# A change to a kernel

A Trainium2 kernel in Tile for eight cores. Each change is traced through the code before it is run; then its result is given, and at the end why.

## The inputs

From the reference program:

~~~python
D_MODEL = 2048
BATCH = 1
SEQ = 256
DEPTH = 1
N_META = 16
CHUNK = 64
MIX_WIDTH = D_MODEL
GLA_WIDTH = MIX_WIDTH // 2
POOL_WIDTH = MIX_WIDTH - GLA_WIDTH
GLA_HEADS = 4
GLA_DV = GLA_WIDTH // GLA_HEADS
GLA_DK = GLA_DV // 2
GLA_KW = GLA_HEADS * GLA_DK
GATE_RANK = 16
GATE_TAU = 16.0
POOL_WINDOWS = (2, 4, 8, 16)
POOL_GROUPS = len(POOL_WINDOWS)
POOL_GC = POOL_WIDTH // POOL_GROUPS
D_FF = 4 * D_MODEL
EPS = 1e-6
SPLIT_POINTS = (
    GLA_KW,
    2 * GLA_KW,
    2 * GLA_KW + GLA_WIDTH,
    2 * GLA_KW + 2 * GLA_WIDTH,
    2 * GLA_KW + 2 * GLA_WIDTH + GATE_RANK,
)
D_IN = 2 * GLA_KW + 2 * GLA_WIDTH + GATE_RANK + POOL_WIDTH
kernel_name = "hybrid_gla_multiscale_pool_meta"
_drawn_inputs = setup_float32
def setup_float32(seed: int = 0) -> dict:
    key = jax.random.key(0)
    ks = jax.random.split(key, 16)
    f32 = jnp.float32
    nrm = lambda k, shape, s: jax.random.normal(k, shape, f32) * s
    return {
        "x": nrm(ks[0], (BATCH, SEQ, D_MODEL), 1.0),
        "meta_tokens": nrm(ks[1], (N_META, D_MODEL), 1.0),
        "norm1_w": 1.0 + nrm(ks[2], (DEPTH, D_MODEL), 0.02),
        "w_in": nrm(ks[3], (DEPTH, D_MODEL, D_IN), D_MODEL ** -0.5),
        "gate_w2": nrm(ks[4], (DEPTH, GATE_RANK, GLA_KW), GATE_RANK ** -0.5),
        "gate_b": nrm(ks[5], (DEPTH, GLA_KW), 0.1),
        "gla_norm_w": 1.0 + nrm(ks[6], (DEPTH, GLA_DV), 0.02),
        "pool_w": nrm(ks[7], (DEPTH, POOL_GROUPS, POOL_GC, POOL_GC), POOL_GC ** -0.5),
        "pool_scale": 1.0 + nrm(ks[8], (DEPTH, POOL_WIDTH), 0.1),
        "w_out": nrm(ks[9], (DEPTH, MIX_WIDTH, D_MODEL), MIX_WIDTH ** -0.5),
        "norm2_w": 1.0 + nrm(ks[10], (DEPTH, D_MODEL), 0.02),
        "mlp_w1": nrm(ks[11], (DEPTH, D_MODEL, D_FF), D_MODEL ** -0.5),
        "mlp_w2": nrm(ks[12], (DEPTH, D_FF, D_MODEL), D_FF ** -0.5),
        "final_norm_w": 1.0 + nrm(ks[13], (D_MODEL,), 0.02),
    }
def setup_float32(seed=0):
    import zlib
    import numpy as np
    out = dict(_drawn_inputs(seed))
    spreads = {}
    factors = {'norm1_w': 3.012,
     'gate_b': 3.486,
     'gla_norm_w': 20.308,
     'norm2_w': 10.806,
     'final_norm_w': 21.343,
     'pool_scale': 3.202}
    for name, (base, spread) in spreads.items():
        noise = np.random.default_rng([zlib.crc32(name.encode()), seed]).standard_normal(out[name].shape)
        drawn = base * np.exp(spread * noise) if base else spread * noise
        out[name] = __import__('jax').numpy.asarray(drawn.astype(out[name].dtype))
    for name, factor in factors.items():
        out[name] = (out[name] * factor).astype(out[name].dtype)
    return out
def setup_inputs():
    return {k: jnp.asarray(v).astype(jnp.bfloat16) for k, v in setup_float32(0).items()}
~~~

## The kernel

This version passes the check below.

~~~python
import math
import ml_dtypes
import numpy as np
from concourse import mybir, bass
F32 = mybir.dt.float32
BF = mybir.dt.bfloat16
I32 = mybir.dt.int32
ALU = mybir.AluOpType
ACTF = mybir.ActivationFunctionType
AX = mybir.AxisListType
GROUPS = [list(range(8))]
EPS = 1e-6
D = 2048
KT = 16
def input_shard_spec():
    ax = ("core_a", "core_b", "hbm")
    head = ("core_a", "core_b")
    return {
        "gate_w2": (None, None, head),
        "gate_b": (None, head),
        "gla_norm_w": (None, "hbm"),
        "pool_w": (None, head, "hbm", None),
        "pool_scale": (None, head),
        "w_out": (None, None, ax),
        "norm2_w": (None, ax),
        "mlp_w1": (None, None, ax),
        "mlp_w2": (None, ax, None),
        "final_norm_w": (ax,),
    }
def _tables():
    ident = np.eye(128, dtype=np.float32)
    causal = (np.arange(128)[:, None] <= np.arange(128)[None, :]).astype(np.float32)
    sel8 = np.zeros((128, 16), np.float32)
    for p in range(128):
        sel8[p, p // 8] = 1.0
    common = np.concatenate([ident, causal, sel8], axis=1)
    per = np.zeros((8, 128, 258), np.float32)
    per16 = np.zeros((8, 16, 128), np.float32)
    for pid in range(8):
        w = (2, 4, 8, 16)[pid // 2]
        cur = np.zeros((128, 128), np.float32)
        prev = np.zeros((128, 128), np.float32)
        for t in range(128):
            for u in range(t - w + 1, t + 1):
                if u >= 0:
                    cur[u, t] += 1.0 / w
                else:
                    prev[128 + u, t] += 1.0 / w
            cur[t, t] -= 1.0
        per[pid, :, 0:128] = cur
        per[pid, :, 128:256] = prev
        per[pid, :, 256 + pid // 4] = 1.0
        per16[pid] = prev[112:128]
    return common.astype(ml_dtypes.bfloat16), per.astype(ml_dtypes.bfloat16), per16.astype(ml_dtypes.bfloat16)
def kernel(tc, ins, outs):
    nc = tc.nc
    x, meta, w_in = ins["x"], ins["meta_tokens"], ins["w_in"]
    out = outs[0]
    common_np, per_np, per16_np = _tables()
    c_tab = nc.inline_tensor(common_np, name="common_table")
    p_tab = nc.inline_tensor(per_np, name="core_table")
    p16_tab = nc.inline_tensor(per16_np, name="meta_table")
    from contextlib import ExitStack
    with ExitStack() as es:
        W = es.enter_context(tc.sbuf_pool(name="w", bufs=1))
        psT = es.enter_context(tc.psum_pool(name="psT", bufs=4))
        psA = es.enter_context(tc.psum_pool(name="psA", bufs=4))
        def sb(shape, dt, name, tag=None):
            return W.tile(shape, dt, name=name, tag=tag or name)
        def ptf(shape, name):
            return psT.tile(shape, F32, name=name, tag="T")
        def pt(shape, dt, name):
            return psT.tile(shape, dt, name=name, tag="T")
        def pa(shape, name):
            return psA.tile(shape, F32, name=name, tag="A")
        PIECES = [[(0, 64), (64, 64), (128, 64), (192, 64)], [(0, 64), (64, 64), (128, 64), (192, 32), (224, 32)]]
        C0 = 192
        NR = [144, 128]
        COL = [0, 144]
        poolG = [sb([128, 8, 256], BF, f"poolG{b}") for b in range(2)]
        glaG = [sb([128, 8, 130], BF, f"glaG{b}") for b in range(2)]
        hG = [sb([128, 8, 258], BF, f"hG{b}") for b in range(2)]
        rG = [[sb([128, 8, n], BF, f"rG{b}_{j}") for j, (_, n) in enumerate(PIECES[b])] for b in range(2)]
        fG = [[sb([128, 8, C0], BF, f"fGa{b}"), sb([128, 8, 260 - C0], BF, f"fGb{b}")] for b in range(2)]
        pP = [sb([128, 16, NR[b]], BF, f"pP{b}") for b in range(2)]
        rA = [sb([128, 8, NR[b]], BF, f"rA{b}") for b in range(2)]
        rB = [sb([128, 8, NR[b]], BF, f"rB{b}") for b in range(2)]
        shared = [t[:] for t in rA + rB + poolG + glaG + hG + rG[0] + rG[1] + fG[0] + fG[1]]
        cc = es.enter_context(tc.collective(replica_groups=GROUPS, shared_outs=shared, sems=24))
        es.enter_context(tc.manual_schedule())
        sems = list(cc.sems)
        def gather(dst, src):
            s = sems.pop()
            inc = cc.remote_dma_broadcast_einops(dst[:].bitcast(I32), src[:].bitcast(I32), remote_sem=s, repeat="R p f -> S p R f")
            cc.wait_inc(s, inc, acquire=[dst[:]])
        def a2a(dst, src):
            s = sems.pop()
            inc = cc.remote_dma_broadcast_einops(dst[:], src, remote_sem=s, rearrange="R p S c -> S p R c")
            cc.wait_inc(s, inc, acquire=[dst[:]])
        AHEAD = 4
        stream = []
        hold = {}
        def paced(out_, in_):
            d = nc.sync.dma_start(out=out_, in_=in_)
            if len(stream) in hold:
                tc.add_manual_dep(d.ins, hold[len(stream)].ins.name,
                                  mybir.DependencyInfo(mybir.DependencyClass.Sync, mybir.DependencyReason.DATA), reason="exchange first")
            if len(stream) >= AHEAD:
                tc.add_manual_dep(d.ins, stream[-AHEAD].ins.name,
                                  mybir.DependencyInfo(mybir.DependencyClass.Sync, mybir.DependencyReason.DATA), reason="pace")
            stream.append(d)
        ctab = sb([128, 272], BF, "ctab")
        xb = [sb([128, D], BF, f"x{b}") for b in range(2)]
        xm = sb([16, D], BF, "xm")
        xm8 = sb([128, 256], BF, "xm8")
        n1r = sb([16, 128], BF, "n1r")
        wg = sb([128, KT, 16], BF, "wg")
        win = sb([128, KT, 512], BF, "win")
        gw2 = sb([16, 128], BF, "gw2")
        gbr = sb([1, 128], BF, "gbr")
        vecs = sb([5, 128], BF, "vecs")
        ptab = sb([128, 258], BF, "ptab")
        tprev16 = sb([16, 128], BF, "ptab16")
        pw = sb([128, 256], BF, "pw")
        wv = w_in[0].rearrange("(k p) c -> p k c", p=128)
        nc.scalar.dma_start(out=ctab[:], in_=c_tab[:, :])
        for hf in range(2):
            nc.sync.dma_start(out=xb[0][:, hf * 1024:hf * 1024 + 1024], in_=x[0, 0:128, hf * 1024:hf * 1024 + 1024])
        nc.scalar.dma_start(out=n1r[:], in_=ins["norm1_w"][0, :].rearrange("(k p) -> k p", p=128))
        nc.scalar.dma_start(out=xm[:], in_=meta[:, :])
        nc.scalar.preload_act_table_set("natural_log_exp_and_others")
        pid = nc.sync.partition_id()
        col = pid * 512 + (pid + 2) // 8 * 16
        def load_win(k0, k1):
            nc.sync.dma_start(out=win[:, k0:k1, :], in_=wv[:, k0:k1, bass.ds(col, 512)])
        load_win(0, 3)
        load_win(3, 6)
        nc.sync.dma_start(out=xm8[:], in_=meta[:, :].rearrange("r (c f) -> (r c) f", f=256))
        nc.sync.dma_start(out=wg[:], in_=wv[:, :, 3072:3088])
        load_win(6, 9)
        nc.sync.dma_start(out=gw2[:], in_=ins["gate_w2"][0, :, :])
        nc.sync.dma_start(out=gbr[:], in_=ins["gate_b"][:, :])
        load_win(9, 12)
        load_win(12, 14)
        load_win(14, 16)
        nc.sync.dma_start(out=ptab[:], in_=p_tab[bass.ds(pid, 1), :, :].rearrange("a p c -> p (a c)"))
        nc.sync.dma_start(out=tprev16[:], in_=p16_tab[bass.ds(pid, 1), :, :].rearrange("a p c -> p (a c)"))
        nc.sync.dma_start(out=vecs[0:1, :], in_=ins["gla_norm_w"][:, :])
        nc.sync.dma_start(out=vecs[1:3, :], in_=ins["pool_scale"][0, :].rearrange("(a p) -> a p", p=128))
        nc.sync.dma_start(out=vecs[3:5, :], in_=ins["norm2_w"][0, :].rearrange("(a p) -> a p", p=128))
        for hf in range(2):
            nc.sync.dma_start(out=xb[1][:, hf * 1024:hf * 1024 + 1024], in_=x[0, 128:256, hf * 1024:hf * 1024 + 1024])
        nc.sync.dma_start(out=pw[:], in_=ins["pool_w"][0, 0, :, :])
        wo = sb([128, 16, 256], BF, "wo")
        wov = ins["w_out"][0].rearrange("(k p) c -> p k c", p=128)
        xr = sb([128, 2, 256], BF, "xr")
        fnw = sb([128, 256], BF, "fnw")
        fnws = sb([128, 256], F32, "fnws")
        w1 = [sb([128, KT, 256], BF, f"w1_{i}") for i in range(4)]
        w1v = ins["mlp_w1"][0].rearrange("(k p) c -> p k c", p=128)
        w2 = [sb([128, 2, D], BF, f"w2_{i}") for i in range(2)]
        w2v = ins["mlp_w2"][0].rearrange("(m p) c -> p m c", p=128)
        def load_w2(i, dst):
            for m in range(2):
                for c in range(0, D, 1024):
                    paced(dst[:, m, c:c + 1024], w2v[:, 2 * i + m, c:c + 1024])
        def load_w1(i):
            for k in range(0, KT, 4):
                paced(w1[i][:, k:k + 4], w1v[:, k:k + 4, i * 256:(i + 1) * 256])
        def load_weights(part):
            if part == 0:
                paced(xr[:], x[0].rearrange("(b p) c -> p b c", p=128)[:, :, bass.ds(pid * 256, 256)])
                for k in (0, 4, 8, 12):
                    paced(wo[:, k:k + 4], wov[:, k:k + 4])
                load_w1(0)
                load_w1(1)
            elif part == 1:
                load_w1(2)
                load_w1(3)
            elif part == 2:
                load_w2(0, w2[0])
            else:
                for i in range(1, 4):
                    load_w2(i, w2[i])
                paced(fnw[:], ins["final_norm_w"][:].partition_broadcast(128))
        zero = sb([128, 256], BF, "zero")
        nc.vector.memset(zero[:], 0.0)
        def warm(n, into=None):
            ps = pt([128, 256], F32, "warm")[:] if into is None else into
            for _ in range(n):
                nc.tensor.matmul(ps, zero[:, 0:128], zero[:, 0:ps.shape[1]], start=True, stop=True)
        onesf = sb([128, 128], F32, "onesf")
        nc.gpsimd.memset(onesf[:], 1.0)
        onesb = sb([128, 272], BF, "onesb")
        nc.gpsimd.memset(onesb[:], 1.0)
        epsb = {}
        for n_ in (256, D):
            epsb[n_] = sb([128, 1], F32, f"eps{n_}")
            nc.gpsimd.memset(epsb[n_][:], n_ * EPS)
        sT = [sb([128, 128], BF, f"sT{b}") for b in range(2)]
        for b in range(2):
            nc.gpsimd.memset(sT[b][:], 0.0)
        ident = ctab[:, 0:128]
        identf = sb([128, 128], F32, "identf")
        causal = sb([128, 128], I32, "causal")
        sel8 = sb([128, 16], F32, "sel8")
        nc.gpsimd.tensor_copy(sel8[:], ctab[:, 256:272])
        nc.gpsimd.tensor_copy(identf[:], ident)
        nc.gpsimd.tensor_copy(causal[:], ctab[:, 128:256])
        b80 = sb([128, 1], F32, "b80")
        nc.gpsimd.memset(b80[:], 80.0)
        tcur, tprev = ptab[:, 0:128], ptab[:, 128:256]
        flags = sb([128, 2], F32, "flags")
        mIb = [sb([128, 128], BF, f"mI{i}") for i in range(2)]
        mI = [t[:] for t in mIb]
        def half_selectors():
            nc.gpsimd.tensor_copy(flags[:], ptab[:, 256:258])
            for i in range(2):
                nc.gpsimd.tensor_scalar(out=mI[i], in0=ident, scalar1=flags[:, i:i + 1], scalar2=None, op0=ALU.mult)
        def vec_cols(src, n, name, scale=1.0):
            ps = pt([128, 16], BF, "psvec")
            nc.tensor.transpose(ps[:, 0:n], src[0:n, :], ident[0:n, 0:n])
            t = sb([128, n], F32, name)
            nc.vector.tensor_scalar(out=t[:], in0=ps[:, 0:n], scalar1=scale, scalar2=None, op0=ALU.mult)
            return t
        xT = sb([128, KT, 272], BF, "xT")
        junk = sb([128, D], BF, "junk")
        R = sb([128, 272], F32, "R")
        rm = sb([16, 1], F32, "rm")
        def rsq(dst, src, n):
            nc.scalar.activation(dst, src, ACTF.Ln, bias=epsb[n][0:dst.shape[0], :])
            nc.scalar.activation(dst, dst, ACTF.Exp, scale=-0.5)
        def trans_q(b, k0):
            ps = pt([128, 4, 128], BF, "psx")
            for k in range(4):
                nc.tensor.transpose(ps[:, k, :], xb[b][:, (k0 + k) * 128:(k0 + k + 1) * 128], ident)
            return ps
        def trans_x(b, half):
            ps = pt([128, 8, 128], BF, "psx")
            for k8 in range(8):
                k = half * 8 + k8
                nc.tensor.transpose(ps[:, k8, :], xb[b][:, k * 128:(k + 1) * 128], ident)
            return ps
        def evac_x(b, half, ps, act=False, q=None):
            c0 = 16 + 128 * b
            if q is not None:
                k0 = 8 * half + 4 * q
                nc.vector.tensor_tensor(out=xT[:, k0:k0 + 4, c0:c0 + 128], in0=ps[:, 4 * q:4 * q + 4],
                                        in1=n1[:, k0:k0 + 4].unsqueeze(2).to_broadcast([128, 4, 128]), op=ALU.mult)
            elif act:
                for k8 in range(8):
                    nc.scalar.activation(xT[:, 8 * half + k8, c0:c0 + 128], ps[:, k8, :], ACTF.Copy, scale=n1[:, 8 * half + k8:8 * half + k8 + 1])
            else:
                nc.vector.tensor_tensor(out=xT[:, 8 * half:8 * half + 8, c0:c0 + 128], in0=ps[:],
                                        in1=n1[:, 8 * half:8 * half + 8].unsqueeze(2).to_broadcast([128, 8, 128]), op=ALU.mult)
        ss = sb([128, 2], F32, "ss")
        rs = sb([128, 2], F32, "rs")
        ssm = sb([128, 1], F32, "ssm")
        rstd = [rs[:, b:b + 1] for b in range(2)]
        ssh = sb([128, 2], F32, "ssh")
        def stats(b):
            if b == 0:
                nc.scalar.activation(junk[:], xb[b][:], ACTF.Square, accum_out=ss[:, b:b + 1])
            else:
                for hf in range(2):
                    nc.scalar.activation(junk[:, hf * 1024:hf * 1024 + 1024], xb[b][:, hf * 1024:hf * 1024 + 1024], ACTF.Square, accum_out=ssh[:, hf:hf + 1])
        def stats_meta():
            nc.scalar.activation(junk[:, 0:256], xm8[:], ACTF.Square, accum_out=ssm[:])
            psz = pt([16, 1], F32, "psz")
            nc.tensor.matmul(psz[:], sel8[:], ssm[:], start=True, stop=True)
            return psz
        def make_R(b):
            c0, n = ((0, 16), (16, 128), (144, 128))[b]
            ps = (ptf if b < 2 else pa)([128, 128], "psR")
            r = rm[:] if b == 0 else rstd[b - 1]
            nc.tensor.matmul(ps[:, 0:n], r.to_broadcast([n, 128]), identf[0:n, 0:n], start=True, stop=True)
            nc.vector.tensor_copy(R[:, c0:c0 + n], ps[:, 0:n])
        COL = [0, 144]
        def proj_mm(ps, b, blk, k0, k1):
            n, c0 = NR[b], COL[b]
            for k in range(k0, k1):
                nc.tensor.matmul(ps, win[:, k, blk * 128:blk * 128 + 128], xT[:, k, c0:c0 + n], start=(k == 0), stop=(k == KT - 1))
        def send_proj(b, pss):
            n = NR[b]
            pay = pP[b]
            dst = pay[:, 0:8, :].rearrange("p (i d) c -> p i d c", d=2)
            nb = 4 // len(pss)
            for t, ps in enumerate(pss):
                src = ps.unsqueeze(2).to_broadcast([128, nb, 2, n])
                if t % 2 == 0:
                    nc.scalar.copy(dst[:, t * nb:(t + 1) * nb], src)
                else:
                    nc.vector.tensor_copy(dst[:, t * nb:(t + 1) * nb], src)
            a2a(rA[b], pay[:, 0:8, :])
            two = pay[:].rearrange("p (h s two) c -> p h s two c", h=2, two=2)
            last = nc.vector.tensor_copy(two[:, 1, :, 0, :], two[:, 0, :, 0, :])
            a2a(rB[b], pay[:].rearrange("p (s two) c -> p s two c", two=2)[:, :, 0, :])
            return last
        nat_m = sb([16, 256], BF, "nat_m")
        nat = [sb([128, 256], BF, f"nat{b}") for b in range(2)]
        def natural_mm(b, meta_rows=False, pool=None):
            o = 0 if meta_rows else NR[b] - 128
            n = 16 if meta_rows else 128
            ps = (pool or pa)([n, 2, 128], "psn")
            for vi in range(2):
                for i in range(2):
                    nc.tensor.matmul(ps[:, vi, :], rB[b][:, 2 + 4 * vi + i, o:o + n], mI[i], start=(i == 0), stop=(i == 1))
            return ps[:].rearrange("p a c -> p (a c)")
        LNQS = -0.5 * math.log(128.0)
        EQ2 = sb([128, 256], F32, "EQ")
        EK2 = sb([128, 256], F32, "EK")
        EQ = [EQ2[:, 128 * b:128 * b + 128] for b in range(2)]
        EK = [EK2[:, 128 * b:128 * b + 128] for b in range(2)]
        sc = sb([128, 4], F32, "sc")
        bias = sb([128, 4], F32, "bias")
        Em = sb([128, 16], F32, "Em")
        gT = sb([16, 272], BF, "gT")
        glr_m = sb([16, 16], BF, "glr_m")
        glr = sb([128, 2, 16], BF, "glr")
        psgl = {}
        def gate_proj(g):
            n, c0 = (16, 0) if g == 0 else (128, 128 * g - 112)
            psgl[g] = pt([128, 16], F32, "psgl")
            for k in range(KT):
                nc.tensor.matmul(psgl[g][0:n, :], xT[:, k, c0:c0 + n], wg[:, k, :], start=(k == 0), stop=(k == KT - 1))
        def gate_low(b):
            nc.vector.tensor_scalar(out=glr[:, b, :], in0=psgl[1 + b][:], scalar1=rstd[b], scalar2=None, op0=ALU.mult)
            if b == 0:
                nc.vector.tensor_scalar(out=glr_m[:], in0=psgl[0][0:16, :], scalar1=rm[:], scalar2=None, op0=ALU.mult)
        def gate_in(b):
            ps = (psT if b == 0 else psA).tile([16, 144], BF, name="psgT", tag="T" if b == 0 else "A")
            nc.tensor.transpose(ps[:, 16:144], glr[:, b, :], ident)
            if b == 0:
                nc.tensor.transpose(ps[:, 0:16], glr_m[:], ident[0:16, 0:16])
            lo = 16 * b
            nc.vector.tensor_copy(gT[:, COL[b]:COL[b] + NR[b]], ps[:, lo:144])
        ab = sb([128, 272], F32, "ab")
        mn = sb([128, 272], F32, "mn")
        G = sb([128, 272], F32, "G")
        E = sb([128, 2, 256], F32, "E")
        def gates(b):
            cs = slice(COL[b], COL[b] + NR[b])
            pg = (ptf if b == 0 else pa)([128, 144], "pg")[:, 0:NR[b]]
            nc.tensor.matmul(pg, gw2[:], gT[:, cs], start=True, stop=False)
            nc.tensor.matmul(pg, gbr[:], onesb[0:1, 0:NR[b]], start=False, stop=True)
            nc.scalar.activation(ab[:, cs], pg, ACTF.Abs)
            nc.vector.tensor_scalar(out=mn[:, cs], in0=pg, scalar1=0.0, scalar2=None, op0=ALU.min)
            nc.scalar.activation(ab[:, cs], ab[:, cs], ACTF.Exp, scale=-1.0)
            nc.scalar.activation(ab[:, cs], ab[:, cs], ACTF.Ln, bias=1.0)
        def cumulate(b):
            cs = slice(COL[b], COL[b] + NR[b])
            nc.vector.tensor_tensor_scan(out=G[:, cs], data0=mn[:, cs], data1=ab[:, cs],
                                         initial=0.0 if b == 0 else G[:, 143:144], op0=ALU.add, op1=ALU.subtract)
        def decays(b):
            r0, r1, g0 = G[:, 79:80], G[:, 207:208], G[:, 15:16]
            r = (r0, r1)[b]
            nc.gpsimd.tensor_scalar(out=bias[:, 2 * b:2 * b + 1], in0=r, scalar1=1.0 / 16, scalar2=None, op0=ALU.mult)
            nc.gpsimd.tensor_scalar(out=bias[:, 2 * b + 1:2 * b + 2], in0=r, scalar1=-1.0 / 16, scalar2=LNQS, op0=ALU.mult, op1=ALU.add)
            if b == 0:
                nc.gpsimd.tensor_tensor(out=sc[:, 0:1], in0=r0, in1=g0, op=ALU.subtract)
                nc.gpsimd.tensor_scalar(out=Em[:], in0=G[:, 0:16], scalar1=g0, scalar2=None, op0=ALU.subtract)
            else:
                nc.gpsimd.tensor_tensor(out=sc[:, 1:2], in0=r1, in1=r0, op=ALU.subtract)
                nc.gpsimd.tensor_tensor(out=sc[:, 2:3], in0=r1, in1=g0, op=ALU.subtract)
        def expo(b):
            rows = slice(16 + 128 * b, 144 + 128 * b)
            es = slice(128 * b, 128 * b + 128)
            nc.scalar.activation(E[:, 1, es], G[:, rows], ACTF.Exp, scale=-1.0 / 16, bias=bias[:, 2 * b:2 * b + 1])
            nc.scalar.activation(E[:, 0, es], G[:, rows], ACTF.Exp, scale=1.0 / 16, bias=bias[:, 2 * b + 1:2 * b + 2])
            if b == 0:
                nc.scalar.activation(Em[:], Em[:], ACTF.Exp, scale=-1.0 / 16)
                nc.scalar.activation(sc[:, 0:1], sc[:, 0:1], ACTF.Exp, scale=1.0 / 16)
            else:
                nc.scalar.activation(sc[:, 1:3], sc[:, 1:3], ACTF.Exp, scale=1.0 / 16)
        def expo_rows(b):
            rows = slice(16 + 128 * b, 144 + 128 * b)
            es = slice(128 * b, 128 * b + 128)
            nc.vector.tensor_tensor(out=EK[b], in0=E[:, 1, es], in1=R[:, rows], op=ALU.mult)
            nc.vector.tensor_tensor(out=EQ[b], in0=E[:, 0, es], in1=R[:, rows], op=ALU.mult)
            if b == 0:
                nc.gpsimd.tensor_tensor(out=Em[:], in0=Em[:], in1=R[:, 0:16], op=ALU.mult)
        ppay = [sb([128, 256], BF, f"ppay{b}") for b in range(2)]
        cv = [sb([128, 128], BF, f"cv{b}") for b in range(2)]
        def pool_conv(b):
            ps = pt([128, 128], F32, "psc")
            if b == 0:
                nc.tensor.matmul(ps[:], nat_m[:, 128:256], tprev16, start=True, stop=False)
            else:
                nc.tensor.matmul(ps[:], nat[0][:, 128:256], tprev, start=True, stop=False)
            nc.tensor.matmul(ps[:], nat[b][:, 128:256], tcur, start=False, stop=True)
            nc.vector.tensor_copy(cv[b][:], ps[:])
        def pool_mm(b):
            ps2 = [(pa if b == 0 else ptf)([128, 128], "psp") for _ in range(2)]
            for dh in range(2):
                nc.tensor.matmul(ps2[dh][:], pw[:, dh * 128:(dh + 1) * 128], cv[b][:], start=True, stop=True)
            return ps2
        gpay = [sb([128, 130], BF, f"gpay{b}") for b in range(2)]
        S0 = sb([128, 128], F32, "S0")
        ki = [sb([128, 128], BF, f"ki{b}") for b in range(2)]
        qd = [sb([128, 128], BF, f"qd{b}") for b in range(2)]
        Sb = [sb([128, 128], BF, f"Sb{b}") for b in range(2)]
        ke = sb([128, 16], BF, "ke")
        keT = sb([16, 128], BF, "keT")
        kn = sb([128, 128], BF, "kn")
        rr = [sb([128, 128], F32, f"rr{b}") for b in range(2)]
        er = [sb([128, 128], F32, f"er{b}") for b in range(2)]
        o2 = [sb([128, 128], BF, f"o2{b}") for b in range(2)]
        def keys(b):
            o = NR[b] - 128
            nc.vector.tensor_tensor(out=ki[b][:], in0=rA[b][:, 1, o:o + 128], in1=EK[b], op=ALU.mult)
            nc.vector.tensor_tensor(out=qd[b][:], in0=rA[b][:, 0, o:o + 128], in1=EQ[b], op=ALU.mult)
            if b == 0:
                nc.vector.tensor_tensor(out=ke[:], in0=rA[0][:, 1, 0:16], in1=Em[:], op=ALU.mult)
        def scores(b):
            pss = pt([128, 128], F32, "pss")
            nc.tensor.matmul(pss[:], ki[b][:], qd[b][:], start=True, stop=True)
            return pss
        def mask(b, pss):
            nc.vector.copy_predicated(sT[b][:], causal[:], pss[:])
        def meta_keys():
            ps = pt([16, 128], BF, "pske")
            nc.tensor.transpose(ps[:], ke[:], ident)
            return ps
        def meta_state():
            ps0 = pa([128, 128], "ps0")
            nc.tensor.matmul(ps0[:], keT[:], nat_m[:, 0:128], start=True, stop=True)
            nc.vector.tensor_scalar(out=Sb[0][:], in0=ps0[:], scalar1=sc[:, 0:1], scalar2=None, op0=ALU.mult)
            return ps0
        def gla_o(b):
            pso = pa([128, 128], "pso")
            nc.tensor.matmul(pso[:], nat[b][:, 0:128], sT[b][:], start=True, stop=False)
            nc.tensor.matmul(pso[:], Sb[b][:], qd[b][:], start=False, stop=True)
            return pso
        Sd = sb([128, 128], F32, "Sd")
        def block_state():
            pskn = pt([128, 128], BF, "pskn")
            nc.tensor.transpose(pskn[:], ki[0][:], ident)
            nc.vector.tensor_copy(kn[:], pskn[:])
            psd = pt([128, 128], F32, "psd")
            nc.tensor.matmul(psd[:], kn[:], nat[0][:, 0:128], start=True, stop=True)
            nc.scalar.copy(Sd[:], psd[:])
        def next_state():
            nc.scalar.activation(S0[:], S0[:], ACTF.Copy, scale=sc[:, 2:3])
            nc.vector.scalar_tensor_tensor(out=Sb[1][:], in0=Sd[:], scalar=sc[:, 1:2], in1=S0[:], op0=ALU.mult, op1=ALU.add)
        def r_mm(b, pool=None):
            o = NR[b] - 128
            psr = (pool or pa)([128, 128], "psr")
            for i in range(2):
                nc.tensor.matmul(psr[:], mI[i], rB[b][:, 4 + i, o:o + 128], start=(i == 0), stop=(i == 1))
            return psr
        def mix(b, fill, mid=lambda: None, early=lambda: None):
            psr = r_mm(b, None if b == 0 else ptf)
            psn = natural_mm(b, pool=None if b == 0 else ptf)
            psm_ = natural_mm(0, True) if b == 0 else None
            nc.vector.tensor_tensor(out=rr[b][:], in0=psr[:], in1=R[:, 16 + 128 * b:144 + 128 * b], op=ALU.mult)
            nc.scalar.activation(nat[b][:], psn, ACTF.Copy, scale=rstd[b])
            early()
            nc.scalar.activation(er[b][:], rr[b][:], ACTF.Relu, bias=b80[:])
            nc.scalar.activation(er[b][:], er[b][:], ACTF.Exp, scale=-1.0, bias=b80[:])
            nc.scalar.activation(er[b][:], er[b][:], ACTF.Ln, bias=1.0)
            nc.scalar.activation(er[b][:], er[b][:], ACTF.Exp, scale=-1.0)
            if b == 0:
                nc.vector.tensor_scalar(out=nat_m[:], in0=psm_, scalar1=rm[:], scalar2=None, op0=ALU.mult)
            fill(0)
            ps0 = meta_state() if b == 0 else None
            pool_conv(b)
            pso = gla_o(b)
            fill(1)
            mid()
            ps2 = pool_mm(b)
            nc.scalar.activation(o2[b][:], pso[:], ACTF.Square)
            nc.vector.scalar_tensor_tensor(out=rr[b][:], in0=rr[b][:], scalar=glaw[:], in1=er[b][:], op0=ALU.mult, op1=ALU.mult)
            nc.vector.tensor_tensor(out=gpay[b][:, 0:128], in0=pso[:], in1=rr[b][:], op=ALU.mult)
            fill(3)
            pq = pt([128, 1], F32, "pq")
            nc.tensor.matmul(pq[:], o2[b][:], onesb[:, 0:1], start=True, stop=True)
            nc.vector.tensor_copy(gpay[b][:, 128:130].bitcast(F32), pq[:])
            gather(glaG[b], gpay[b])
            fill(2)
            nc.scalar.activation(ppay[b][:, 128:256], ps2[1][:], ACTF.Copy, scale=vc[:, 2:3])
            last = nc.vector.tensor_scalar(out=ppay[b][:, 0:128], in0=ps2[0][:], scalar1=vc[:, 1:2], scalar2=None, op0=ALU.mult)
            gather(poolG[b], ppay[b])
            if b == 0:
                nc.scalar.copy(S0[:], ps0[:])
            return last
        hres = [sb([128, 256], F32, f"hres{b}") for b in range(2)]
        hpay = [sb([128, 258], BF, f"hpay{b}") for b in range(2)]
        ysb = sb([128, 4, 256], BF, "ysum")
        hb = [sb([128, 256], BF, f"hb{b}") for b in range(2)]
        jk = [sb([128, 256], BF, f"jk{b}") for b in range(2)]
        ha = [sb([128, 256], F32, f"ha{b}") for b in range(2)]
        rh = [sb([128, 4], F32, f"rh{b}") for b in range(2)]
        def pool_sum(b):
            pv = poolG[b][:].rearrange("p (g j) c -> p g j c", j=2)
            for g2 in range(2):
                gs = slice(2 * g2, 2 * g2 + 2)
                nc.vector.tensor_tensor(out=ysb[:, gs], in0=pv[:, gs, 0, :], in1=pv[:, gs, 1, :], op=ALU.add)
        def wout_pool(b, then=lambda: None):
            h = hres[b]
            psp = pt([128, 256], F32, "psp2")
            for i in range(8):
                g, dh = i // 2, i % 2
                nc.tensor.matmul(psp[:], ysb[:, g, dh * 128:(dh + 1) * 128], wo[:, 8 + i, :], start=(i == 0), stop=(i == 7))
            nc.vector.tensor_tensor(out=hb[b][:], in0=psp[:], in1=h[:], op=ALU.add)
            then()
            last = send_h(b)
            nc.vector.tensor_tensor(out=h[:], in0=psp[:], in1=h[:], op=ALU.add)
            return last
        def head_rstd(b):
            ssg = glaG[b][:, :, 128:130].bitcast(F32).rearrange("p (h j) c -> p h (j c)", j=2)
            nc.vector.tensor_tensor(out=rh[b][:], in0=ssg[:, :, 0], in1=ssg[:, :, 1], op=ALU.add)
            rsq(rh[b][:], rh[b][:], 256)
        def wout_gla(b):
            h = hres[b]
            ph = []
            for hd in range(4):
                ph.append((pa if hd < 2 or b == 0 else ptf)([128, 256], "ph"))
                for j in range(2):
                    r = hd * 2 + j
                    nc.tensor.matmul(ph[hd][:], glaG[b][:, r, 0:128], wo[:, r, :], start=(j == 0), stop=(j == 1))
            nc.scalar.activation(ha[b][:], ph[1][:], ACTF.Copy, scale=rh[b][:, 1:2])
            nc.vector.scalar_tensor_tensor(out=h[:], in0=ph[0][:], scalar=rh[b][:, 0:1], in1=xr[:, b, :], op0=ALU.mult, op1=ALU.add)
            pool_sum(b)
            nc.vector.scalar_tensor_tensor(out=ha[b][:], in0=ph[2][:], scalar=rh[b][:, 2:3], in1=ha[b][:], op0=ALU.mult, op1=ALU.add)
            nc.vector.scalar_tensor_tensor(out=h[:], in0=ph[3][:], scalar=rh[b][:, 3:4], in1=h[:], op0=ALU.mult, op1=ALU.add)
            nc.vector.tensor_tensor(out=h[:], in0=h[:], in1=ha[b][:], op=ALU.add)
        def send_h(b):
            ps = pt([128, 2, 128], BF, "pth")
            for ct in range(2):
                nc.tensor.transpose(ps[:, ct, :], hb[b][:, ct * 128:(ct + 1) * 128], ident)
            nc.scalar.activation(jk[b][:], hb[b][:], ACTF.Square, accum_out=hpay[b][:, 256:258].bitcast(F32))
            last = nc.vector.tensor_tensor(out=hpay[b][:, 0:256].rearrange("p (t c) -> p t c", t=2), in0=ps[:],
                                           in1=vc[:, 3:5].unsqueeze(2).to_broadcast([128, 2, 128]), op=ALU.mult)
            gather(hG[b], hpay[b])
            return last
        aTb = sb([128, 2, 8, 128], BF, "aT")
        aT = [aTb[:, b] for b in range(2)]
        r2 = [sb([128, 1], F32, f"r2_{b}") for b in range(2)]
        def mlp_scale(b):
            if True:
                nc.vector.tensor_reduce(out=r2[b][:], in_=hG[b][:, :, 256:258].bitcast(F32).rearrange("p r c -> p (r c)"), axis=AX.X, op=ALU.add)
                nc.vector.tensor_scalar(out=r2[b][:], in0=r2[b][:], scalar1=1.0 / D, scalar2=EPS, op0=ALU.mult, op1=ALU.add)
                nc.vector.reciprocal(r2[b][:], r2[b][:])
        psu = {}
        def mlp1(b, mps, pool=None, part=None):
            for mp in mps:
                if part in (None, 0):
                    psu[0] = (pool or pa)([128, 2, 128], "psu")
                ps = psu[0]
                for m2 in range(2):
                    if part is not None and part // 2 != m2:
                        continue
                    for k in range(KT) if part is None else range(part % 2 * 8, part % 2 * 8 + 8):
                        r, ct = k // 2, k % 2
                        nc.tensor.matmul(ps[:, m2, :], w1[mp][:, k, m2 * 128:(m2 + 1) * 128],
                                         hG[b][:, r, ct * 128:(ct + 1) * 128], start=(k == 0), stop=(k == KT - 1))
                if part not in (None, 3):
                    continue
                up = sb([128, 2, 128], BF, f"up{b}_{mp}", tag=f"up{mp % 2}")
                nc.scalar.activation(up[:], ps[:], ACTF.Relu)
                nc.vector.tensor_tensor(out=aT[b][:, 2 * mp:2 * mp + 2, :], in0=up[:], in1=ps[:], op=ALU.mult)
        def w2r(m, piece):
            c0, n = piece
            return w2[m // 2][:, m % 2, :].rearrange("p (s c) -> p s c", s=8)[:, :, c0:c0 + n]
        def send_y(b, j, ps, act):
            pay = sb([128, 8, PIECES[b][j][1]], BF, f"mp{b}_{j}")
            if act:
                nc.scalar.activation(pay[:], ps[:], ACTF.Copy, scale=r2[b][:])
            else:
                nc.vector.tensor_scalar(out=pay[:], in0=ps[:], scalar1=r2[b][:], scalar2=None, op0=ALU.mult)
            a2a(rG[b][j], pay[:])
        pm = []
        def mlp2_stream(b, m0, m1):
            if m0 == 0:
                pm.extend(pa([128, 8, 64], "psm2") for _ in range(4))
            for m in range(m0, m1):
                for j in range(4):
                    nc.tensor.matmul(pm[j][:], aT[b][:, m, :], w2r(m, PIECES[b][j]), start=(m == 0), stop=(m == 7))
        def mlp2_piece(b, j, act):
            ps = pt([128, 8, PIECES[b][j][1]], F32, "psm3")
            for m in range(8):
                nc.tensor.matmul(ps[:], aT[b][:, m, :], w2r(m, PIECES[b][j]), start=(m == 0), stop=(m == 7))
            send_y(b, j, ps, act)
        y = [sb([128, 256], F32, f"y{b}") for b in range(2)]
        fpay = [[sb([128, C0], BF, f"fpa{b}"), sb([128, 260 - C0], BF, f"fpb{b}")] for b in range(2)]
        psy = {}
        ysum = [sb([128, 256], F32, f"ys{b}") for b in range(2)]
        def sum_piece(b, j, pe=False):
            c0, n = PIECES[b][j]
            if not pe:
                nc.vector.tensor_reduce(out=ysum[b][:, c0:c0 + n], in_=rG[b][j][:].rearrange("p r c -> p c r"), axis=AX.X, op=ALU.add)
                src = ysum[b][:, c0:c0 + n]
            else:
                ps = pa([128, n], "psy")
                for r in range(8):
                    nc.tensor.matmul(ps[:], ident, rG[b][j][:, r, :], start=(r == 0), stop=(r == 7))
                src = ps[:]
            nc.vector.tensor_tensor(out=y[b][:, c0:c0 + n], in0=src, in1=hres[b][:, c0:c0 + n], op=ALU.add)
        def send_f(b, part):
            c0, c1 = (0, C0) if part == 0 else (C0, 256)
            n = c1 - c0
            jk = sb([128, n], BF, f"jf{b}_{part}")
            nc.scalar.activation(jk[:], y[b][:, c0:c1], ACTF.Square,
                                 accum_out=fpay[b][1][:, 256 - C0 + 2 * part:256 - C0 + 2 * part + 2].bitcast(F32))
            last = nc.vector.tensor_tensor(out=fpay[b][part][:, 0:n], in0=y[b][:, c0:c1], in1=fnws[:, c0:c1], op=ALU.mult)
            gather(fG[b][part], fpay[b][part])
            return last
        r3 = [sb([128, 1], F32, f"r3_{b}") for b in range(2)]
        ot = {}
        def final_rstd(b):
            nc.vector.tensor_reduce(out=r3[b][:], in_=fG[b][1][:, :, 256 - C0:260 - C0].bitcast(F32), axis=AX.XY, op=ALU.add)
            rsq(r3[b][:], r3[b][:], D)
            ot[b] = sb([128, 8, 256], BF, f"ot{b}", tag=f"x{b}")
        def final_scale(b, r0, r1, act):
            nc.vector.tensor_scalar(out=ot[b][:, r0:r1, 0:C0], in0=fG[b][0][:, r0:r1, :], scalar1=r3[b][:], scalar2=None, op0=ALU.mult)
            if act:
                nc.scalar.activation(ot[b][:, r0:r1, C0:256], fG[b][1][:, r0:r1, 0:256 - C0], ACTF.Copy, scale=r3[b][:])
            else:
                nc.vector.tensor_scalar(out=ot[b][:, r0:r1, C0:256], in0=fG[b][1][:, r0:r1, 0:256 - C0], scalar1=r3[b][:], scalar2=None, op0=ALU.mult)
        def final_store(b, r0, r1):
            return nc.sync.dma_start(out=out[0, b * 128:(b + 1) * 128, r0 * 256:r1 * 256].rearrange("p (r c) -> p r c", c=256), in_=ot[b][:, r0:r1, :])
        warm(11)
        t0 = trans_x(0, 0)
        n1 = vec_cols(n1r, 16, "n1", D ** 0.5)
        t1 = [trans_q(0, 8), trans_q(0, 12)]
        psm = pt([128, KT, 16], BF, "psm")
        for k in range(KT):
            nc.tensor.transpose(psm[:, k, :], xm[:, k * 128:(k + 1) * 128], ident[0:16, 0:16])
        evac_x(0, 0, t0)
        nc.vector.tensor_tensor(out=xT[:, :, 0:16], in0=psm[:], in1=n1[:].unsqueeze(2).to_broadcast([128, KT, 16]), op=ALU.mult)
        nc.vector.tensor_tensor(out=xT[:, 8:12, 16:144], in0=t1[0][:], in1=n1[:, 8:12].unsqueeze(2).to_broadcast([128, 4, 128]), op=ALU.mult)
        stats(0)
        for k in range(4):
            nc.scalar.activation(xT[:, 12 + k, 16:144], t1[1][:, k, :], ACTF.Copy, scale=n1[:, 12 + k:13 + k])
        rsq(rs[:, 0:1], ss[:, 0:1], D)
        pp0 = [pa([128, 1, 144], "pst")[:] for _ in range(4)]
        def proj0(k0, k1):
            for k in range(k0, k1):
                for blk in range(4):
                    proj_mm(pp0[blk][:, 0], 0, blk, k, k + 1)
        def proj1(blk, k0=0, k1=KT):
            proj_mm(pp1[blk // 2][:, blk % 2], 1, blk, k0, k1)
        warm(6, pp0[0][:, 0])
        proj0(0, 6)
        gate_proj(1)
        gate_proj(0)
        psz = stats_meta()
        rsq(rm[:], psz[:], D)
        gate_low(0)
        make_R(1)
        proj0(6, 9)
        gate_in(0)
        proj0(9, 11)
        gates(0)
        proj0(11, 12)
        make_R(0)
        cumulate(0)
        decays(0)
        proj0(12, 16)
        expo(0)
        half_selectors()
        hold[3] = send_proj(0, pp0)
        expo_rows(0)
        t2 = trans_x(1, 0)
        t3 = trans_x(1, 1)
        vc = vec_cols(vecs, 5, "vc")
        glaw = sb([128, 1], F32, "glaw")
        nc.vector.tensor_scalar(out=glaw[:], in0=vc[:, 0:1], scalar1=16.0, scalar2=None, op0=ALU.mult)
        stats(1)
        nc.gpsimd.tensor_tensor(out=ss[:, 1:2], in0=ssh[:, 0:1], in1=ssh[:, 1:2], op=ALU.add)
        evac_x(1, 0, t2)
        pp1 = [pt([128, 2, 128], F32, "pst")[:] for _ in range(2)]
        warm(16)
        keys(0)
        for k in range(4):
            nc.scalar.activation(xT[:, 8 + k, 144:272], t3[:, k, :], ACTF.Copy, scale=n1[:, 8 + k:9 + k])
        proj1(0, 0, 8)
        pss0 = scores(0)
        pske = meta_keys()
        def fill0(i):
            if i == 0:
                proj1(2, 0, 4)
                warm(2)
            elif i == 1:
                warm(1)
            elif i == 2:
                proj1(2, 4, 12)
                proj1(0, 8, 12)
            else:
                warm(2)
        def early0():
            mask(0, pss0)
            nc.vector.tensor_copy(keT[:], pske[:])
        last = mix(0, fill0, early=early0)
        hold[9] = last
        load_weights(0)
        rsq(rs[:, 1:2], ss[:, 1:2], D)
        evac_x(1, 1, t3, q=1)
        block_state()
        warm(2)
        head_rstd(0)
        wout_gla(0)
        proj1(0, 12, 16)
        proj1(2, 12, 16)
        gate_proj(2)
        gate_low(1)
        hold[13] = wout_pool(0, lambda: proj1(1, 0, 8))
        gate_in(1)
        proj1(1, 8, 16)
        gates(1)
        proj1(3)
        make_R(2)
        hold[14] = send_proj(1, pp1)
        load_weights(1)
        cumulate(1)
        decays(1)
        warm(3)
        expo(1)
        expo_rows(1)
        w2b = sb([128, 4, D], BF, "w2b", tag="win")
        for i in range(2):
            w2.append(w2b[:, 2 * i:2 * i + 2])
        def mlp1p(mp, *parts):
            for p in parts:
                mlp1(0, [mp], None, p)
        mlp1p(0, 0, 1, 2)
        keys(1)
        next_state()
        mlp1p(0, 3)
        mlp1p(1, 0, 1)
        pss1 = scores(1)
        def fill1(i):
            if i == 0:
                mlp1p(1, 2)
            elif i == 1:
                mlp1p(1, 3)
        hold[21] = mix(1, fill1, early=lambda: mask(1, pss1))
        load_weights(2)
        mlp1p(2, 0, 1, 2, 3)
        mlp1p(3, 0)
        head_rstd(1)
        wout_gla(1)
        mlp1p(3, 1)
        hold[25] = wout_pool(1, lambda: mlp1p(3, 2))
        load_weights(3)
        mlp1p(3, 3)
        mlp_scale(0)
        mlp2_stream(0, 0, 2)
        mlp_scale(1)
        mlp1(1, [0, 1, 2, 3], ptf)
        nc.vector.tensor_scalar(out=fnws[:], in0=fnw[:], scalar1=D ** 0.5, scalar2=None, op0=ALU.mult)
        mlp2_stream(0, 2, 8)
        for j in range(4):
            send_y(0, j, pm[j], j % 2 == 0)
        mlp2_piece(1, 0, True)
        for j in range(4):
            sum_piece(0, j)
        send_f(0, 0)
        send_f(0, 1)
        mlp2_piece(1, 1, False)
        sum_piece(1, 0)
        mlp2_piece(1, 2, True)
        final_rstd(0)
        sum_piece(1, 1)
        for h in range(2):
            final_scale(0, 4 * h, 4 * h + 4, False)
        mlp2_piece(1, 3, True)
        mlp2_piece(1, 4, False)
        sum_piece(1, 2, True)
        send_f(1, 0)
        sum_piece(1, 3, True)
        sum_piece(1, 4, True)
        last = send_f(1, 1)
        for h in range(2):
            d = final_store(0, 4 * h, 4 * h + 4)
            tc.add_manual_dep(d.ins, last.ins.name,
                              mybir.DependencyInfo(mybir.DependencyClass.Sync, mybir.DependencyReason.DATA), reason="exchange first")
        final_rstd(1)
        for h in range(4):
            final_scale(1, 2 * h, 2 * h + 2, True)
            final_store(1, 2 * h, 2 * h + 2)
~~~

## The check

Each version is built for the chip and then run in the instruction-level simulator with its race detector on. The run must end, and the outputs must be finite and agree with the reference within bounds. A version can fail by a data race, a semaphore race, a deadlock, NaN or inf, wrong values, a read of memory that it has not written, or a refusal by the build. The simulator fills memory that was never written with NaN and refuses most reads of bytes that still belong to an earlier tile. Tile gives a tile its slot at its first write; tiles of one tag take their slots in the order in which the code first writes them, while other ready work may be reordered; a deadlock over slots is found when the kernel is built.

## Change 1, to the kernel above

~~~diff
--- before.py
+++ after.py
@@ -453,14 +453,18 @@
             psn = natural_mm(b, pool=None if b == 0 else ptf)
             psm_ = natural_mm(0, True) if b == 0 else None
             nc.vector.tensor_tensor(out=rr[b][:], in0=psr[:], in1=R[:, 16 + 128 * b:144 + 128 * b], op=ALU.mult)
-            nc.scalar.activation(nat[b][:], psn, ACTF.Copy, scale=rstd[b])
-            early()
+            if b == 0:
+                nc.vector.tensor_scalar(out=nat[b][:], in0=psn, scalar1=rstd[b], scalar2=None, op0=ALU.mult)
+            else:
+                nc.scalar.activation(nat[b][:], psn, ACTF.Copy, scale=rstd[b])
+                early()
             nc.scalar.activation(er[b][:], rr[b][:], ACTF.Relu, bias=b80[:])
             nc.scalar.activation(er[b][:], er[b][:], ACTF.Exp, scale=-1.0, bias=b80[:])
             nc.scalar.activation(er[b][:], er[b][:], ACTF.Ln, bias=1.0)
             nc.scalar.activation(er[b][:], er[b][:], ACTF.Exp, scale=-1.0)
             if b == 0:
                 nc.vector.tensor_scalar(out=nat_m[:], in0=psm_, scalar1=rm[:], scalar2=None, op0=ALU.mult)
+                early()
             fill(0)
             ps0 = meta_state() if b == 0 else None
             pool_conv(b)
@@ -489,6 +493,7 @@
         hb = [sb([128, 256], BF, f"hb{b}") for b in range(2)]
         jk = [sb([128, 256], BF, f"jk{b}") for b in range(2)]
         ha = [sb([128, 256], F32, f"ha{b}") for b in range(2)]
+        hc = sb([128, 256], F32, "hc", tag="junk")
         rh = [sb([128, 4], F32, f"rh{b}") for b in range(2)]
         def pool_sum(b):
             pv = poolG[b][:].rearrange("p (g j) c -> p g j c", j=2)
@@ -520,8 +525,9 @@
                     nc.tensor.matmul(ph[hd][:], glaG[b][:, r, 0:128], wo[:, r, :], start=(j == 0), stop=(j == 1))
             nc.scalar.activation(ha[b][:], ph[1][:], ACTF.Copy, scale=rh[b][:, 1:2])
             nc.vector.scalar_tensor_tensor(out=h[:], in0=ph[0][:], scalar=rh[b][:, 0:1], in1=xr[:, b, :], op0=ALU.mult, op1=ALU.add)
+            nc.scalar.activation(hc[:], ph[2][:], ACTF.Copy, scale=rh[b][:, 2:3])
+            nc.gpsimd.tensor_tensor(out=ha[b][:], in0=hc[:], in1=ha[b][:], op=ALU.add)
             pool_sum(b)
-            nc.vector.scalar_tensor_tensor(out=ha[b][:], in0=ph[2][:], scalar=rh[b][:, 2:3], in1=ha[b][:], op0=ALU.mult, op1=ALU.add)
             nc.vector.scalar_tensor_tensor(out=h[:], in0=ph[3][:], scalar=rh[b][:, 3:4], in1=h[:], op0=ALU.mult, op1=ALU.add)
             nc.vector.tensor_tensor(out=h[:], in0=h[:], in1=ha[b][:], op=ALU.add)
         def send_h(b):
@@ -656,24 +662,28 @@
         make_R(0)
         cumulate(0)
         decays(0)
-        proj0(12, 16)
+        proj0(12, 14)
+        for blk in range(4):
+            proj_mm(pp0[blk][:, 0], 0, blk, 14, 16)
+        hold[3] = send_proj(0, pp0)
         expo(0)
         half_selectors()
-        hold[3] = send_proj(0, pp0)
         expo_rows(0)
         t2 = trans_x(1, 0)
         t3 = trans_x(1, 1)
-        vc = vec_cols(vecs, 5, "vc")
+        vc_ps = pt([128, 16], BF, "psvec")
+        nc.tensor.transpose(vc_ps[:, 0:5], vecs[0:5, :], ident[0:5, 0:5])
+        vc = sb([128, 5], F32, "vc")
         glaw = sb([128, 1], F32, "glaw")
-        nc.vector.tensor_scalar(out=glaw[:], in0=vc[:, 0:1], scalar1=16.0, scalar2=None, op0=ALU.mult)
         stats(1)
         nc.gpsimd.tensor_tensor(out=ss[:, 1:2], in0=ssh[:, 0:1], in1=ssh[:, 1:2], op=ALU.add)
-        evac_x(1, 0, t2)
-        pp1 = [pt([128, 2, 128], F32, "pst")[:] for _ in range(2)]
-        warm(16)
+        evac_x(1, 0, t2, q=0)
+        evac_x(1, 0, t2, q=1)
+        pp1 = [psA.tile([128, 2, 128], F32, name="pst", tag="A")[:], pt([128, 2, 128], F32, "pst")[:]]
+        warm(10)
         keys(0)
-        for k in range(4):
-            nc.scalar.activation(xT[:, 8 + k, 144:272], t3[:, k, :], ACTF.Copy, scale=n1[:, 8 + k:9 + k])
+        nc.vector.tensor_copy(vc[:], vc_ps[:, 0:5])
+        nc.vector.tensor_scalar(out=glaw[:], in0=vc[:, 0:1], scalar1=16.0, scalar2=None, op0=ALU.mult)
         proj1(0, 0, 8)
         pss0 = scores(0)
         pske = meta_keys()
@@ -682,12 +692,9 @@
                 proj1(2, 0, 4)
                 warm(2)
             elif i == 1:
+                proj1(2, 4, 8)
+            elif i == 3:
                 warm(1)
-            elif i == 2:
-                proj1(2, 4, 12)
-                proj1(0, 8, 12)
-            else:
-                warm(2)
         def early0():
             mask(0, pss0)
             nc.vector.tensor_copy(keT[:], pske[:])
@@ -695,16 +702,14 @@
         hold[9] = last
         load_weights(0)
         rsq(rs[:, 1:2], ss[:, 1:2], D)
-        evac_x(1, 1, t3, q=1)
+        evac_x(1, 1, t3)
         block_state()
         warm(2)
         head_rstd(0)
         wout_gla(0)
-        proj1(0, 12, 16)
-        proj1(2, 12, 16)
-        gate_proj(2)
-        gate_low(1)
-        hold[13] = wout_pool(0, lambda: proj1(1, 0, 8))
+        proj1(0, 8, 16)
+        hold[13] = wout_pool(0, lambda: (proj1(2, 8, 16), gate_proj(2), gate_low(1)))
+        proj1(1, 0, 8)
         gate_in(1)
         proj1(1, 8, 16)
         gates(1)
~~~

### Trace

1. The diff, in order.
- `mix`: for b == 0, `nat[0]` is evacuated from `psn` on VectorE, and `early()` moves after `nat_m`.
- `hc`: new [128,256] F32 tile under tag `junk`.
- `wout_gla`: `ph[2]` goes through ScalarE into `hc`, then GpSimd adds it into `ha`.
- `proj0(12, 16)` is split, and `send_proj(0)` moves before `expo(0)`.
- `vc` is now transposed early into `vc_ps` (tag T) and copied later, followed by `glaw`.
- `evac_x(1,0)` runs in quarters.
- `pp1[0]` moves from tag T to tag A.
- The warm counts change.
- The ScalarE evacuation of k 8..11 is removed, and `evac_x(1,1,t3)` becomes full.
- `fill0`, and the order of `proj1` and `gate_proj(2)` around `wout_pool(0)`, change.

2. `nat[0]`: `tensor_scalar(out=nat[b][:], in0=psn, scalar1=rstd[b])`. There is one PSUM input, an fp32 [128,1] scalar and an SBUF bf16 output. The VectorE rule in the Trainium skill's "PSUM — Partial Sum Buffer" allows at most one tensor input from PSUM, and this has one. `rs[:,0:1]` is written by the first `rsq`. Legal, same value.

3. `early0` reads `pss0` and `pske`. Both are written before `mix(0)`. `meta_state` reads `keT` after `fill(0)`, and `early()` stands before `fill(0)`. `sT[0]` is first read in `gla_o(0)`, later still. Closed.

4. `hc`: 256 × 4 = 1024 bytes in the `junk` slot of 2048 × 2 = 4096 bytes, so there is no growth. Does `hc` take the slot before `junk` is finished? `junk` is first written in `stats(0)`, then in `stats_meta` and `stats(1)`. The first write of `hc` is in `wout_gla(0)`. No later line names `junk`. The `tile()` call stands earlier, but the slot goes by first write, so the order is junk, then hc. The second use in `wout_gla(1)` rewrites `hc` after GpSimd's read, a tracked dependence. Closed.

5. The GpSimd add: `in0=hc`, `in1=ha[b]`, out `ha[b]`, all SBUF fp32. GpSimd cannot touch PSUM, and no operand is there. Its sum is ph1·r1 + ph2·r2, as before. VectorE reads `ha` in the last add, which follows in code. The values agree.

6. `proj0(12,14)` plus the per-block loop over 14..15 covers k = 12, 13, 14, 15 once for each of the four banks. `stop` falls at k = 15 and `start` only at k = 0. `send_proj(0)` then reads finished sums. `expo` and `half_selectors` do not feed it. `mI` is written before `mix(0)` reads it.

7. Semaphores: each `gather` or `a2a` still pops one, in the same call order, with no call added. Part 0 issues 1 + 4 + 4 + 4 = 13 paced loads, so `hold[13]` is still set before part 1 looks it up. `hold[3]` is set before `load_weights(0)`. The send `hold[13]` names needs `wo` and `xr`, loads 0..4, which do not wait for it. No cycle.

8. `vc`: `vc_ps[:, 0:5]` is transposed from `vecs`, and `tensor_copy(vc[:], vc_ps[:, 0:5])` fills all five columns. `glaw` follows on VectorE. First readers of both are in `mix(0)`. An odd-length 2-byte transpose zeroes the half-word after its last element (column 5), which nobody reads.

9. xT for block 1: quarters q = 0 and q = 1 write k 0..3 and 4..7. `proj1(0,0,8)`, `proj1(2,0,4)` and `proj1(2,4,8)` read only those. The full `evac_x(1,1,t3)` writes k 8..15 before `proj1(0,8,16)`, `proj1(2,8,16)` and `gate_proj(2)`. No unwritten read.

10. Accumulation bits. `pp1[0]` holds blocks 0 and 1 in one bank, and `start` clears the bank's bits. Block 0 runs 0..8 then 8..16, and block 1 starts afterwards. Block 2 runs 0..4, 4..8, 8..16, and block 3 starts after `gates(1)`. No group is cut open.

11. Tag T, four banks. Before `keys(0)`: `t2` (evacuated before warm), `t3`, `vc_ps`, warm, at most four. Then `vc_ps` is released; `t3`, `pss0`, `pske` make three. After `early()`: `t3`, `pp1[1]`, plus warm, `psc` or `pq`, at most four. In `wout_pool(0)`: `pp1[1]`, `psp`, `psgl[2]`; `gate_low(1)` reads the last inside the lambda; then `pth`. At most four.

12. Tag A, four banks. `pp1[0]` is held from `proj1(0,0,8)` to `send_proj(1)`. At the start of `mix(0)`: `pp1[0]`, `psr`, `psn`, meta `psn` = 4. `ps0` reuses a bank whose reader is already in code. At `pool_mm(0)`: `pp1[0]`, `ps0`, `pso`, `ps2[0]` = 4, and `ps2[1]` is the fifth. The matmul for `ps2[1]` needs a release, while the readers of `pso` stand later in code.

13. Is that a cycle? `pso` is read by `nc.scalar.activation(o2[b][:], pso[:], ACTF.Square)` and by the `gpay` multiply. The first needs `pso` only. The second needs `rr`, `er` and `glaw`. None needs `ps2[1]`, and in ScalarE and VectorE order both stand before the `ps2` readers. TensorE stalls, the other engines proceed, and `pso` frees its bank. Other ready work may be scheduled meanwhile, so the wait resolves.

14. The same count in `wout_gla(0)`: `pp1[0]` + `ph[0..3]` = 5. `ph[3]` waits for a bank. The ScalarE read of `ph[1]` needs `rh[0]`, and the VectorE read of `ph[0]` needs `rh[0]` and `xr`. Neither needs `ph[3]`. `ps0` was released by the `S0` copy, which needs no later matmul. This resolves likewise, unless `manual_schedule` makes allocation follow strict program order across engines; the printed lines do not show that.

15. Later tag A tiles: `psgT`, `pg` and `psR` join `pp1[0]`, at most four. `send_proj(1)` frees it before the mlp tiles.

16. Forecast: arithmetic, writes, semaphores and accumulation groups all close. The riskiest new access is the fifth tag-A tile, at `ps2[1]` and at `ph[3]`. It closes on the independent readers of `pso` and of `ph[0]`/`ph[1]`. The remaining doubt is a slot deadlock at the build, and a pass is the likelier result.

Verdict before the run: it passes the check (chance of passing: 66 in 100).

### Result

The version passed the check.

## Why change 1 passed

A near version deadlocked:

~~~text
concourse.bass_interp.DeadlockException: Deadlock detected!
Tile hc_265 (needed by I-660, InstActivation from kernel.py::528) is waiting for a slot of tag 'ab' of pool 'w' (bufs=1); all of that tag's slots are held by ab_227.
If the tiles on a line above must be live at the same time, raise bufs= for their tag or give some of them another tag.
Core 0, ins I-661, InstTensorTensor from kernel.py::529 deadlocked waiting for instruction I-660, InstActivation from kernel.py::528 to complete in instruction I-661
Core 0, ins I-665, InstTensorTensor from kernel.py::532 deadlocked waiting for instruction I-661, InstTensorTensor from kernel.py::529 to complete in instruction I-665
[cut]
~~~

From that version to this one:

~~~diff
--- before.py
+++ after.py
@@ -494,5 +494,5 @@
         jk = [sb([128, 256], BF, f"jk{b}") for b in range(2)]
         ha = [sb([128, 256], F32, f"ha{b}") for b in range(2)]
-        hc = sb([128, 256], F32, "hc", tag="ab")
+        hc = sb([128, 256], F32, "hc", tag="junk")
         rh = [sb([128, 4], F32, f"rh{b}") for b in range(2)]
         def pool_sum(b):
~~~

`hc` is new and takes a slot that another tile already had. Under tag `junk`, the slot's 4096 bytes hold its 1024. The old tenant's last accesses are the `Square` writes in `stats(1)`, which stand before the first write of `hc` in `wout_gla(0)`. No later line touches `junk`, so the slot is free when `nc.scalar.activation(hc[:], ph[2][:], ACTF.Copy, scale=rh[b][:, 2:3])` needs it.

The near version differs only in `tag="ab"`. `ab` is written in `gates(0)` and again in `gates(1)`, which the code calls after `wout_gla(0)`. One `ab` tile therefore stays live across the first write of `hc`, with bufs=1. The message says exactly this: `hc_265` waits for the slot of tag 'ab', held by `ab_227`. The later `ScalarE` work of `gates(1)` likely stands behind the waiting copy, I-660, so the release could not come. The message then names the GpSimd add I-661 and I-665, which is likely a VectorE add in `wout_gla`, waiting behind it.

The deciding rule comes from the given Tile rules and the message: a slot is taken at first write and is free only after the old tile's last access.

The two five-tile peaks of tag A also resolve, because readers of `pso`, `ph[0]` and `ph[1]` do not need the waiting tile.

On a chip. No chip run of this version is shown, and a pass in the simulator leaves that open.

The trace in hindsight. The forecast was right. Step 4 decided it: it placed the first write of `hc` after the last use of `junk` and noted that no later line names `junk`. That is the condition the near version broke.

Step 8 is false in "First readers of both are in `mix(0)`": `vc` is first read by the `glaw` `tensor_scalar`, before `mix(0)`; only `glaw` is first read there. The copy into `vc` precedes both, so its closing stands.

The result settles the doubt left open in steps 14 and 16: the fifth tag-A tile at `ps2[1]` and at `ph[3]` gets its bank. Step 14's proviso about `manual_schedule` rested on builder behaviour not printed.

To carry over. When a new tile is given an existing tag with bufs=1, check that every access to the old tile, including those in a later call of the same helper, stands before the new tile's first write; matching size is not enough.
